# A change to a kernel

A Trainium2 kernel in Tile for eight cores. Each change is traced through the code before it is run; then its result is given, and at the end why.

## The inputs

From the reference program:

~~~python
D_MODEL = 1024
BATCH = 1
SEQ = 1024
DEPTH = 1
CHUNK = 64
N_MEM = 256
HGRN_HEADS = 4
HGRN_DK = 128
HGRN_DV = 128
HGRN_QK = HGRN_HEADS * HGRN_DK
HGRN_WIDTH = HGRN_HEADS * HGRN_DV
SB_HEADS = 8
SB_HEAD_DIM = 64
SB_WIDTH = SB_HEADS * SB_HEAD_DIM
SB_BLOCK = 128
XATTN_HEADS = 4
XATTN_HEAD_DIM = D_MODEL // XATTN_HEADS
D_FF = ((8 * D_MODEL // 3 + 255) // 256) * 256
EPS = 1e-6
IN_SIZES = (HGRN_QK, HGRN_QK, HGRN_WIDTH, HGRN_WIDTH, SB_WIDTH, SB_WIDTH, SB_WIDTH)
IN_OFFSETS = tuple(int(v) for v in np.cumsum(IN_SIZES)[:-1])
D_IN = int(sum(IN_SIZES))
kernel_name = 'hybrid_hgrn2_stickbreaking_xattn_block'
_drawn_inputs = setup_float32
def setup_float32(seed: int = 0) -> dict:
    key = jax.random.key(0)
    ks = jax.random.split(key, 20)
    def w(k, shape, fan_in):
        return jax.random.normal(k, shape, jnp.float32) * fan_in ** -0.5
    def gain(k, shape):
        return 1.0 + 0.02 * jax.random.normal(k, shape, jnp.float32)
    return dict(
        x=jax.random.normal(ks[0], (BATCH, SEQ, D_MODEL), jnp.float32),
        mem=jax.random.normal(ks[1], (BATCH, N_MEM, D_MODEL), jnp.float32),
        g_mix=gain(ks[2], (DEPTH, D_MODEL)),
        w_in=w(ks[3], (DEPTH, D_MODEL, D_IN), D_MODEL),
        lb_table=0.5 * jax.random.normal(ks[4], (DEPTH + 1, HGRN_QK), jnp.float32),
        g_hgrn=gain(ks[5], (DEPTH, HGRN_WIDTH)),
        w_gate=w(ks[6], (DEPTH, D_MODEL, 2 * D_MODEL), D_MODEL),
        w_proj_a=w(ks[7], (DEPTH, HGRN_WIDTH, D_MODEL), HGRN_WIDTH),
        w_proj_b=w(ks[8], (DEPTH, SB_WIDTH, D_MODEL), SB_WIDTH),
        w_out=w(ks[9], (DEPTH, D_MODEL, D_MODEL), D_MODEL),
        g_xattn=gain(ks[10], (DEPTH, D_MODEL)),
        g_mem=gain(ks[11], (DEPTH, D_MODEL)),
        w_xq=w(ks[12], (DEPTH, D_MODEL, D_MODEL), D_MODEL),
        w_xkv=w(ks[13], (DEPTH, D_MODEL, 2 * D_MODEL), D_MODEL),
        w_xo=w(ks[14], (DEPTH, D_MODEL, D_MODEL), D_MODEL),
        g_ffn=gain(ks[15], (DEPTH, D_MODEL)),
        w_ffn_in=w(ks[16], (DEPTH, D_MODEL, 2 * D_FF), D_MODEL),
        w_ffn_out=w(ks[17], (DEPTH, D_FF, D_MODEL), D_FF),
        g_final=gain(ks[18], (D_MODEL,)),
    )
def setup_float32(seed=0):
    import zlib
    import numpy as np
    out = dict(_drawn_inputs(seed))
    spreads = {}
    factors = {'g_mix': 4.231,
     'lb_table': 2.915,
     'g_hgrn': 8.0,
     'g_xattn': 8.0,
     'g_mem': 8.0,
     'g_ffn': 14.431,
     'g_final': 8.453}
    for name, (base, spread) in spreads.items():
        noise = np.random.default_rng([zlib.crc32(name.encode()), seed]).standard_normal(out[name].shape)
        drawn = base * np.exp(spread * noise) if base else spread * noise
        out[name] = __import__('jax').numpy.asarray(drawn.astype(out[name].dtype))
    for name, factor in factors.items():
        out[name] = (out[name] * factor).astype(out[name].dtype)
    return out
def setup_inputs():
    return {k: jnp.asarray(v).astype(jnp.bfloat16) for k, v in setup_float32(0).items()}
~~~

## The kernel

This version passes the check below. Parts that the changes do not touch are left out, as marked.

~~~python
import numpy as np
from concourse import mybir
import concourse.bass as bass
from concourse.libnrt import PhysicalAddress, get_dma_mask_from_physical, logical_to_physical_core_id
BF = mybir.dt.bfloat16
HF = mybir.dt.float16
F32 = mybir.dt.float32
U16 = mybir.dt.uint16
AF = mybir.ActivationFunctionType
ALU = mybir.AluOpType
AX = mybir.AxisListType
RG = [list(range(8))]
EPS = 1e-6
CORES = ("core_a", "core_b", "hbm")
def input_shard_spec():
    return {"w_gate": (None, None, CORES)}
def _consts():
    i = np.arange(128)
    eye = (i[:, None] == i[None, :]).astype(np.float32)
    later = -(i[:, None] >= i[None, :]).astype(np.float32)
    neg = -np.ones((128, 128), np.float32)
    pos = np.ones((128, 128), np.float32)
# ... lines 23 to 32 left out
def kernel(tc, ins, outs):
# ... lines 34 to 36 left out
    V, S, G, T = nc.vector, nc.scalar, nc.gpsimd, nc.tensor
# ... lines 38 to 41 left out
    def load(out, in_, eng=None, depth=4):
        d = (eng or nc.sync).dma_start(out=out, in_=in_)
        if len(window) >= depth:
            tc.add_manual_dep(d.ins, window[-depth].ins.name, sync_dep, reason="prefetch window")
        window.append(d)
        return d
    def after(a, b):
        tc.add_manual_dep(a.ins, b.ins.name, order_dep, reason="order")
        return a
# ... lines 51 to 55 left out
    ):
        rot = tc.sbuf_pool(name="rot", bufs=2)
        rp = rot.__enter__()
        def bank():
            return pp.tile([128, 512], F32, name="bank", tag="bank")
        def zbank():
            return pq.tile([128, 512], F32, name="zbank", tag="z")
        tables = []
        def table(*prev):
            t = S.preload_act_table_set("natural_log_exp_and_others")
            for p in prev:
                after(t, p)
            tables.append(t)
        def after_table(a):
            return after(a, tables[-1])
        table()
        def at(name, shape, dt, off):
            return wp.tile(shape, dt, name=name, offset=off)
        def c4(ap):
            return ap.rearrange("p (c t) -> p c t", t=128)
        x_sb = []
        xin = ins["x"][0]
        wi = ins["w_in"][0].rearrange("(k p) n -> p k n", p=128)
        def load_x(j):
            t = at("x%d" % j, [128, 1024], BF, 2048 * j)
            x_sb.append(t)
            return load(t[:], xin[j * 128:(j + 1) * 128, :], depth=8)
        def load_rows(w, nm, step):
            v = ins[nm][0].rearrange("(k p) n -> p k n", p=128)
            for k in range(0, v.shape[1], step):
                load(w[:, k:k + step, :], v[:, k:k + step, :])
        cb = kp.tile([128, 768], HF, name="cb")
        ident, later, neg, _, strict, fill = (cb[:, i * 128:(i + 1) * 128] for i in range(6))
        idb = kp.tile([128, 128], BF, name="idb")
        gr = kp.tile([32, 128], BF, name="gr")
        lr = kp.tile([2, 128], BF, name="lr")
        oneb = kp.tile([128, 128], BF, name="oneb")
        V.memset(oneb[:], 1.0)
        G.affine_select(idb[:], oneb[:], [[-1, 128]], ALU.is_equal, 0.0, base=0, channel_multiplier=1)
        load_x(0)
        load_x(1)
        nc.scalar.dma_start(out=lr[:], in_=ins["lb_table"][:, bass.ds(nc.scalar.partition_id() % 4 * 128, 128)])
        def load_gain(i):
            nm = ("g_mix", "g_xattn", "g_mem", "g_ffn")[i]
            nc.sync.dma_start(out=gr[8 * i:8 * i + 8, :], in_=ins[nm][0].rearrange("(k p) -> k p", p=128))
        pid = nc.partition_id()
        half = pid // 4
        head = pid % 4
        load_gain(0)
        load_x(2)
        load_x(3)
        load_gain(1)
        load_gain(2)
        load_gain(3)
        ws = at("ws", [128, 8, 192], BF, 32768)
        for i in range(3):
            ws_l = load(ws[:, :, i * 64:(i + 1) * 64], wi[:, :, bass.ds(pid * 64 + (2048 + 512 * i), 64)], depth=8)
        for j in range(4, 8):
            after(load_x(j), ws_l)
        wh = [at("wh%d" % i, [128, 8, 128], BF, 38912 + 2048 * i) for i in range(4)]
        for i, c0 in enumerate((512, 0, 1536, 1024)):
            load(wh[i][:], wi[:, :, bass.ds(head * 128 + c0, 128)])
            if i == 2:
                load(cb[:], cb_d[:])
        wg = at("wg", [128, 8, 256], BF, 55296)
        load(wg[:], ins["w_gate"][0].rearrange("(k p) n -> p k n", p=128))
        ghb = kp.tile([128, 128], BF, name="ghb")
        load(ghb[:], ins["g_hgrn"][0:1, bass.ds(head * 128, 128)].to_broadcast([128, 128]))
        cm = kp.tile([128, 1024], U16, name="cm")
        load(cm[:], cm_d[:])
        eps = kp.tile([128, 1], F32, name="eps")
        V.memset(eps[:], EPS)
        ones32 = kp.tile([128, 128], F32, name="ones32")
        V.memset(ones32[:], 1.0)
        pos_t = kp.tile([128, 128], HF, name="pos_t")
        V.memset(pos_t[:], 1.0)
        pos = pos_t[:]
        zo = kp.tile([128, 2], F32, name="zo")
        V.memset(zo[:, 0:1], 0.0)
        V.memset(zo[:, 1:2], 1.0)
        jm = kp.tile([128, 1], F32, name="jm")
        V.tensor_copy(jm[:], zo[:, bass.ds(half, 1)])
        ss = kp.tile([128, 10], F32, name="ss")
        rs = kp.tile([128, 10], F32, name="rs")
        V.memset(ss[:], 0.0)
        gain = kp.tile([128, 34], F32, name="gain")
        g_mix, g_xat, g_mem, g_ffn = (gain[:, 8 * i:8 * i + 8] for i in range(4))
        lbm = kp.tile([128, 1], F32, name="lbm")
        lbe = kp.tile([128, 2], F32, name="lbe")
        lbs = kp.tile([128, 1], F32, name="lbs")
        lb2 = kp.tile([128, 2], F32, name="lb2")
        nom = kp.tile([128, 1], F32, name="nom")
        gx16 = kp.tile([128, 8], F32, name="gx16")
        rs_own = kp.tile([128, 4], F32, name="rs_own")
        lb0, lb1 = lb2[:, 0:1], lb2[:, 1:2]
        def exchange(dst, src, pattern, repeat=False, stream=None):
            with tc.collective(replica_groups=RG, shared_outs=[dst], sems=1, stream=stream) as cc:
                (recv,) = cc.sems
                kw = {"repeat": pattern} if repeat else {"rearrange": pattern}
                inc = cc.remote_dma_broadcast_einops(dst, src, remote_sem=recv, **kw)
                cc.wait_inc(recv, inc, acquire=[dst])
                return cc.last_trigger
        A2A = "R p S f -> S p R f"
        ALL = "R p f -> S p R f"
        hT = at("hT", [128, 8, 1024], BF, 16384)
        ws2 = at("ws2", [128, 8, 192], HF, 35840)
        wh2 = [at("wh2_%d" % i, [128, 8, 128], HF, 47104 + 2048 * i) for i in range(4)]
        wg2 = at("wg2", [128, 8, 256], HF, 59392)
        rsb = at("rsb", [128, 1024], F32, 96768)
        kT = at("kT", [64, 1024], HF, 72192)
        qT = at("qT", [64, 1024], HF, 74240)
        vv = at("vv", [128, 8, 64], HF, 76288)
        def scaled(dst, src, eng, g=None):
            g = g_mix if g is None else g
            return eng.tensor_tensor(dst, src, g.unsqueeze(2).to_broadcast(list(dst.shape)), op=ALU.mult)
        def turn(j):
            for g2 in range(2):
                tp = (pp if g2 else pq).tile([128, 4, 128], BF, name="tp", tag="bank" if g2 else "z")
                for k in range(4):
                    T.transpose(tp[:, k, :], x_sb[j][:, (g2 * 4 + k) * 128:(g2 * 4 + k + 1) * 128], idb[:])
                dst = hT[:, g2 * 4:g2 * 4 + 4, j * 128:(j + 1) * 128]
                if g2 == 0 or j in (5, 7):
                    V.tensor_copy(dst, tp[:])
                else:
                    S.activation(dst, tp[:], AF.Copy)
        gram = [None, None]
        def squares(j, eng):
            if eng is T:
                if j < 2:
                    gram[j] = pp.tile([128, 2, 128], F32, name="gram", tag="bank")
                g_ = gram[j % 2][:, j // 2, :]
                t = slice(j * 128, j * 128 + 128)
                for k in range(8):
                    T.matmul(g_, hT[:, k, t], hT[:, k, t], start=(k == 0), stop=(k == 7))
                gd = rp.tile([128, 128], F32, name="gd", tag="sqc")
                V.scalar_tensor_tensor(gd[:], g_, 1.0, idb[:], op0=ALU.mult, op1=ALU.mult, accum_out=ss[:, j:j + 1])
            elif eng is S:
                sq = rp.tile([128, 1024], BF, name="sq", tag="hx")
                S.activation(sq[:], x_sb[j][:], AF.Square, accum_out=ss[:, j:j + 1])
            else:
                sq = rp.tile([128, 1024], BF, name="sqd", tag="sqd", bufs=1)
                V.scalar_tensor_tensor(sq[:], x_sb[j][:], 1.0, x_sb[j][:], op0=ALU.mult, op1=ALU.mult,
                                       accum_out=ss[:, j:j + 1])
        dgs = {}
        def rs_a(h4):
            c = slice(h4 * 4, h4 * 4 + 4)
            after_table(S.activation(rs[:, c], ss[:, c], AF.Ln, scale=1.0 / 1024, bias=eps[:]))
            r_ = S.activation(rs[:, c], rs[:, c], AF.Exp, scale=-0.5)
            dgs[h4] = rp.tile([128, 4, 128], HF, name="dg", tag="ma")
            V.tensor_tensor(dgs[h4][:], idb[:].unsqueeze(1).to_broadcast([128, 4, 128]),
                            rs[:, c].unsqueeze(2).to_broadcast([128, 4, 128]), op=ALU.mult)
            return r_
        def rs_b(h4):
            rb = bank()
            T.matmul(rb[:], pos, dgs[h4][:].rearrange("p a t -> p (a t)"), start=True, stop=True)
            S.activation(rsb[:, h4 * 512:h4 * 512 + 512], rb[:], AF.Copy)
        def sb_qk(hf):
            c = slice(hf * 512, hf * 512 + 512)
            qk = zbank()
            for k in range(8):
                T.matmul(qk[:], ws2[:, k, 0:128], hT[:, k, c], start=(k == 0), stop=(k == 7))
            return qk
        def qk_out(hf, qk):
            c = slice(hf * 512, hf * 512 + 512)
            V.scalar_tensor_tensor(qT[:, c], qk[0:64, :], 0.125, rsb[0:64, c], op0=ALU.mult, op1=ALU.mult)
            V.tensor_tensor(kT[:, c], qk[64:128, :], rsb[64:128, c], op=ALU.mult)
        def sb_v(hf):
            vb = zbank()
            for j in range(4):
                for k in range(8):
                    T.matmul(vb[:, j * 64:(j + 1) * 64], hT[:, k, (hf * 4 + j) * 128:(hf * 4 + j + 1) * 128],
                             ws2[:, k, 128:192], start=(k == 0), stop=(k == 7))
            return vb
        def v_out(hf, vb):
            V.tensor_tensor(vv[:, hf * 4:hf * 4 + 4, :], vb[:, 0:256].rearrange("p (j d) -> p j d", d=64),
                            rs[:, hf * 4:hf * 4 + 4].unsqueeze(2).to_broadcast([128, 4, 64]), op=ALU.mult)
        snd_g = kp.tile([128, 8, 2, 128], HF, name="snd_g", tag="x2")
        gbs = {}
        def gates(hf, i, k0=0, k1=8):
            gb = gbs[hf, i] = gbs.get((hf, i)) or bank()
            for k in range(k0, k1):
                T.matmul(gb[:], wg2[:, k, i * 128:(i + 1) * 128], hT[:, k, hf * 512:hf * 512 + 512],
                         start=(k == 0), stop=(k == 7))
        def gates_out(hf, i):
            S.activation(snd_g[:, hf * 4:hf * 4 + 4, i, :], c4(gbs[hf, i][:]), AF.Copy)
        EN = mybir.EngineType
        hand = tc.manual_schedule(engines={EN.PE, EN.Activation, EN.DVE})
        hand.__enter__()
        turn(0)
        turn(1)
        turn(2)
        gp = pq.tile([128, 34], BF, name="gp", tag="z")
        T.transpose(gp[:, 0:32], gr[:], idb[0:32, 0:32])
        T.transpose(gp[:, 32:34], lr[:], idb[0:2, 0:2])
        V.tensor_copy(gain[:], gp[:])
        squares(0, T)
        turn(3)
        squares(3, S)
        squares(1, T)
        squares(2, T)
        scaled(ws2[:, 0:3, :], ws[:, 0:3, :], G, g_mix[:, 0:3])
        scaled(ws2[:, 3:8, :], ws[:, 3:8, :], V, g_mix[:, 3:8])
        squares(4, S)
        V.tensor_tensor(lbm[:], gain[:, 32:33], gain[:, 33:34], op=ALU.max)
        V.tensor_scalar(lbe[:], gain[:, 32:34], lbm[:], None, op0=ALU.subtract)
        rs_a(0)
        lbx = after_table(S.activation(lbe[:], lbe[:], AF.Exp, accum_out=lbs[:]))
        squares(5, S)
        qk0 = sb_qk(0)
        turn(4)
        rs_b(0)
        vb0 = sb_v(0)
        squares(6, S)
        turn(5)
        turn(6)
        turn(7)
        squares(7, S)
        last_rs = rs_a(1)
        qk_out(0, qk0)
        v_out(0, vb0)
        scaled(wh2[0][:], wh[0][:], G)
        scaled(wg2[:, 0:4, :], wg[:, 0:4, :], G, g_mix[:, 0:4])
        scaled(wg2[:, 4:8, :], wg[:, 4:8, :], G, g_mix[:, 4:8])
        qk1 = sb_qk(1)
        rs_b(1)
        vb1 = sb_v(1)
        qk_out(1, qk1)
        scaled(wh2[1][:], wh[1][:], V)
        v_out(1, vb1)
        V.tensor_copy(rs_own[:], rs[:, bass.ds(half * 4, 4)])
        V.reciprocal(lbs[:], lbs[:])
        V.tensor_scalar_mul(lb2[:], lbe[:], lbs[:])
        V.tensor_scalar_mul(nom[:], lb2[:, 1:2], -1.0)
        scaled(wh2[2][:], wh[2][:], G)
        V.tensor_scalar_mul(gx16[:], g_xat, 1.0 / 16)
        mem_sb = at("mem_sb", [128, 2, 1024], BF, 7168)
        w_kv = at("w_kv", [128, 8, 2, 128], BF, 67584)
        load(mem_sb[:], ins["mem"][0].rearrange("(a p) d -> p a d", p=128))
        wkv_v = ins["w_xkv"][0].rearrange("(k p) (b n) -> p k b n", p=128, b=2)
        for b in range(2):
            load(w_kv[:, :, b, :], wkv_v[:, :, b, bass.ds(pid * 128, 128)])
        w_pa = at("w_pa", [128, 4, 1024], BF, 122880)
        w_pb = at("w_pb", [128, 4, 1024], BF, 131072)
        load_rows(w_pa, "w_proj_a", 1)
        load_rows(w_pb, "w_proj_b", 1)
        fp, qp, ip = bank(), bank(), bank()
        def h_cols(dst, i):
            for k in range(8):
                T.matmul(dst[:], wh2[i][:, k, :], hT[:, k, bass.ds(half * 512, 512)], start=(k == 0), stop=(k == 7))
        def h_rows(dst, i):
            for c in range(4):
                h_rows_of(dst, i, c)
        def h_rows_of(dst, i, c):
            for k in range(8):
                T.matmul(dst[:, c * 128:(c + 1) * 128], hT[:, k, bass.ds(half * 512 + c * 128, 128)], wh2[i][:, k, :],
                         start=(k == 0), stop=(k == 7))
        fs = at("fs", [128, 512], F32, 100864)
# ... lines 313 to 320 left out
        gs = at("gs", [128, 4, 128], HF, 114176)
        rsb_own = rsb[:, bass.ds(half * 512, 512)]
        own4 = rs_own[:].unsqueeze(2).to_broadcast([128, 4, 128])
        pieces = []
# ... lines 325 to 327 left out
        for kb in range(7, -1, -1):
            for hf in (1, 0):
                q0, q1 = max(512 * hf, 128 * kb), 512 * hf + 512
                if q0 < q1:
                    order.append((kb, hf, q0, q1))
        ofs = [77312, 86528]
        def soft(fn, *deps):
            for d_ in (last_rs, lbx):
                after(fn, d_)
            softs.append(fn)
        def piece(n):
            kb, hf, q0, q1 = order[n]
            W = q1 - q0
            diag = q0 == 128 * kb
            zp = zbank()
            T.matmul(zp[:, 0:W], kT[:, kb * 128:(kb + 1) * 128], qT[:, q0:q1], start=True, stop=True)
            lbf = at("lbf%d_%d" % (kb, hf), [128, W], HF, ofs[0])
            ofs[0] += 2 * W
            soft(S.activation(lbf[:], zp[:, 0:W], AF.Softplus))
            if diag:
                G.tensor_tensor(lbf[:, 0:128], lbf[:, 0:128], strict, op=ALU.mult)
            pieces.append((kb, hf, q0, q1, W, diag, lbf, tot.get(hf)))
            if kb > 0:
                tot[hf] = (lbf, q0) if hf not in tot else (at("tot%d_%d" % (kb, hf), [128, W], HF, ofs[1]), q0)
                if tot[hf][0] is not lbf:
                    ofs[1] += 2 * W
        def running(n):
            kb, hf, q0, q1, W, diag, lbf, old = pieces[n]
            if old is None or kb == 0:
                return
            t = sums[n]
            o0 = old[1] - q0
            V.tensor_tensor(t[:, o0:W], lbf[:, o0:W], old[0][:], op=ALU.add)
            if o0:
                V.tensor_copy(t[:, 0:o0], lbf[:, 0:o0])
        sums = {}
        def piece_(n):
            piece(n)
            sums[n] = tot[order[n][1]][0] if order[n][0] > 0 else None
# ... lines 367 to 395 left out
        A = at("A", [128, 4, 128], HF, 12288)
# ... lines 397 to 406 left out
        def t_f32(name):
            if name == "dv0":
                return at(name, [128, 512], F32, 109056)
            if name == "dl":
                return at(name, [128, 512], F32, 102912)
            return wp.tile([128, 512], F32, name=name, tag="dl", bufs=3, offset=49152)
        def t_hf(name):
            return wp.tile([128, 512], HF, name=name, tag="el", bufs=5, offset=2048)
        dvs, evs, zts, sps = {}, {}, {}, {}
        MS = (64, 32, 16, 8, 4, 2, 1, 0)
        def pairs(ap, m):
            return c4(ap).rearrange("p c (n two m) -> p c n two m", two=2, m=m)
        def diffs(li, E):
            m = MS[li]
            dvs[li] = t_f32("dv" if li else "dv0")
            b5 = b[:].rearrange("p (n two m) -> p n two m", two=2, m=m)
            d5 = dvs[li][:].rearrange("p (n two m) -> p n two m", two=2, m=m)
            ref = b5[:, :, 0, m - 1:m].to_broadcast([128, 256 // m, m])
            E.tensor_tensor(d5[:, :, 0, :], ref, b5[:, :, 0, :], op=ALU.subtract)
            E.tensor_tensor(d5[:, :, 1, :], b5[:, :, 1, :], ref, op=ALU.subtract)
        def decays(li):
            evs[li] = t_hf("ev")
            after_table(S.activation(evs[li][:], dvs[li][:], AF.Exp))
        def operands(li):
            m = MS[li]
            zts[li] = wp.tile([128, 512], HF, name="zt", tag="zt", bufs=2, offset=13312)
            for i0, o in ((0, kh), (1, qh)):
                V.tensor_tensor(pairs(zts[li][:], m)[:, :, :, i0, :], pairs(evs[li][:], m)[:, :, :, i0, :],
                                o[:].rearrange("p c (n two m) -> p c n two m", two=2, m=m)[:, :, :, i0, :], op=ALU.mult)
        def level(li):
            sps[li] = bank()
            for c in range(4):
                cc_ = slice(c * 128, (c + 1) * 128)
                l_, r_ = (zts[li][:, cc_], zts[li][:, cc_]) if MS[li] else (kh[:, c, :], qh[:, c, :])
                T.matmul(sps[li][:, cc_], l_, r_, start=True, stop=True)
        def keep_level(li):
            if li < 2:
                m = MS[li]
                for r in range(0, 128, 2 * m):
                    S.copy(A[r:r + m, :, r + m:r + 2 * m], c4(sps[li][:])[r:r + m, :, r + m:r + 2 * m])
                return
            mk = cm[:, li * 128:(li + 1) * 128].unsqueeze(1).to_broadcast([128, 4, 128])
            V.copy_predicated(A[:], mk, c4(sps[li][:]))
        oacc = [zbank(), zbank()]
        first = [True, True]
        exps = []
        pzs, aws = {}, {}
        def logits(n):
            kb, hf, q0, q1, W, diag, lbf, old = pieces[n]
            pz = pzs[n] = zbank()
            T.matmul(pz[:, 0:W], kT[:, kb * 128:(kb + 1) * 128], qT[:, q0:q1], start=True, stop=False)
            if old is not None:
                T.matmul(pz[:, old[1] - q0:W], neg, old[0][:], start=False, stop=False, skip_group_check=True)
            if diag:
                T.matmul(pz[:, 0:128], ident, fill, start=False, stop=False, skip_group_check=True)
            T.matmul(pz[:, 0:W], later, lbf[:], start=False, stop=True)
        def weights(n):
            W = pieces[n][4]
            aws[n] = wp.tile([128, 512], HF, name="aw", tag="aw", bufs=2, offset=119136)
            exps.append(after_table(S.activation(aws[n][:, 0:W], pzs[n][:, 0:W], AF.Exp)))
        def values(n):
            kb, hf, q0, q1, W, diag, lbf, old = pieces[n]
            T.matmul(oacc[hf][0:64, q0 - 512 * hf:q1 - 512 * hf], vv[:, kb, :], aws[n][:, 0:W],
                     start=first[hf], stop=(kb == 0), skip_group_check=True)
            first[hf] = False
        gates(0, 0)
        after_table(S.activation(spf[:], spf[:], AF.Exp, scale=-1.0))
        V.tensor_scalar(kh[:], c4(spf[:]), nom[:], lb1, op0=ALU.mult, op1=ALU.add)
        after_table(S.activation(lf[:], spf[:], AF.Ln, scale=lb1, bias=lb0))
        after_table(S.activation(spq[:], spq[:], AF.Exp, scale=-1.0))
        logits(0)
        logits(1)
# ... lines 479 to 508 left out
        tk2 = pp.tile([128, 4, 128], HF, name="tk2", tag="bank")
# ... lines 510 to 561 left out
        gate = kp.tile([128, 16, 128], HF, name="gate")
# ... lines 563 to 569 left out
        xT = kp.tile([128, 8, 128], BF, name="xT")
# ... lines 571 to 576 left out
        after_table(S.activation(spg[:], spg[:], AF.Ln, bias=ones32[:, 0:1]))
        after_table(S.activation(spg[:], spg[:], AF.Exp, scale=-1.0))
        G.tensor_tensor(gs[:], c4(gn[:]), c4(spg[:]), op=ALU.mult)
        G.tensor_tensor(gs[:], gs[:], ghb[:].unsqueeze(1).to_broadcast([128, 4, 128]), op=ALU.mult)
# ... lines 581 to 583 left out
        keep_level(5)
        V.tensor_scalar_mul(stb[0][:], rcv_st[:, bass.ds(head, 1), :].rearrange("p a t -> p (a t)"), jm[:])
        for c in range(1, 4):
            V.scalar_tensor_tensor(stb[c][:], stb[0][:], pre[:, c - 1:c], st[c - 1][:], op0=ALU.mult, op1=ALU.add)
        keep_level(6)
        weights(7)
        values(6)
        keep_level(7)
        ob = bank()
        for c in range(4):
            T.matmul(ob[:, c * 128:(c + 1) * 128], qb[:, c, :], stb[c][:], start=(c == 0), stop=False,
                     skip_group_check=True)
        for c in range(4):
            T.matmul(ob[:, c * 128:(c + 1) * 128], A[:, c, :], vh[:, c, :], start=False, stop=(c == 3),
                     skip_group_check=True)
        oss = kp.tile([128, 4], F32, name="oss")
        ors = kp.tile([128, 4], F32, name="ors")
        for c in range(4):
            osq = rp.tile([128, 128], BF, name="osq", tag="osq")
            S.activation(osq[:], ob[:, c * 128:(c + 1) * 128], AF.Square, accum_out=oss[:, c:c + 1])
        after_table(S.activation(ors[:], oss[:], AF.Ln, scale=1.0 / 128, bias=eps[:]))
        last_ors = S.activation(ors[:], ors[:], AF.Exp, scale=-0.5)
        logits(8)
        values(7)
        weights(8)
        logits(9)
        ya = at("ya", [128, 4, 128], HF, 121184)
        for c in range(4):
            V.scalar_tensor_tensor(ya[:, c, :], ob[:, c * 128:(c + 1) * 128], ors[:, c:c + 1], gs[:, c, :],
                                   op0=ALU.mult, op1=ALU.mult)
        values(8)
        weights(9)
        ty = pp.tile([128, 4, 128], HF, name="ty", tag="bank")
# ... lines 617 to 628 left out
        mT = kp.tile([128, 8, 256], BF, name="mT")
        for a in range(2):
            for g2 in range(2):
                tm = (pp if g2 else pq).tile([128, 4, 128], BF, name="tm", tag="bank" if g2 else "z")
                for k in range(4):
                    T.transpose(tm[:, k, :], mem_sb[:, a, (g2 * 4 + k) * 128:(g2 * 4 + k + 1) * 128], idb[:])
                V.tensor_copy(mT[:, g2 * 4:g2 * 4 + 4, a * 128:(a + 1) * 128], tm[:])
        for a in range(2):
            sq = rp.tile([128, 1024], BF, name="sq", tag="hx")
            S.activation(sq[:], mem_sb[:, a, :], AF.Square, accum_out=ss[:, 8 + a:9 + a])
        exps.append(after_table(S.activation(rs[:, 8:10], ss[:, 8:10], AF.Ln, scale=1.0 / 1024, bias=eps[:])))
        exps.append(after_table(S.activation(rs[:, 8:10], rs[:, 8:10], AF.Exp, scale=-0.5)))
        logits(10)
        values(9)
        weights(10)
        rs_row = kp.tile([128, 128], HF, name="rs_row")
        V.tensor_copy(rs_row[:], rsb[:, bass.ds(pid * 128, 128)])
        def gate_in(a):
            gv = gate[:, a * 8:a * 8 + 8, :]
            V.tensor_tensor(gv, gv, rs_row[:].unsqueeze(1).to_broadcast([128, 8, 128]), op=ALU.mult)
        dgm = rp.tile([128, 2, 128], HF, name="dgm", tag="ma")
        V.tensor_tensor(dgm[:], idb[:].unsqueeze(1).to_broadcast([128, 2, 128]),
                        rs[:, 8:10].unsqueeze(2).to_broadcast([128, 2, 128]), op=ALU.mult)
        gate_in(0)
        gate_in(1)
# ... lines 654 to 658 left out
        V.tensor_copy(snd_yb[:, 4:8, :], c4(oacc[1][0:64, :]))
        S.activation(snd_yb[:, 0:4, :], c4(oacc[0][0:64, :]), AF.Copy)
        sig_table = S.preload_act_table_set("sigmoid_and_others")
        for e in exps:
            after(sig_table, e)
        rcv_yb = kp.tile([64, 8, 128], HF, name="rcv_yb", tag="t4")
        yb_sent = exchange(rcv_yb[:], snd_yb[:], A2A, stream="yb")
        yaT = kp.tile([128, 4, 128], HF, name="yaT")
# ... lines 667 to 674 left out
        def load_in(u, off):
            n = min(4, 22 - 4 * u)
            wi_ = at("f_in%d" % u, [128, 8, 2, n * 128], BF, off)
            st_ = 2 if u < 2 else 4
            for b_ in range(2):
                for k in range(0, 8, st_):
                    load(wi_[:, k:k + st_, b_, :], fv[:, k:k + st_, b_, u * 512:u * 512 + n * 128])
            ffn.append([n, wi_, None])
        def load_out(u, off):
            n = ffn[u][0]
            wo_ = ffn[u][2] = at("f_out%d" % u, [128, n, 1024], BF, off)
            for i in range(n):
                d = load(wo_[:, i, :], fo[:, 4 * u + i, :])
                if u == 0 and i == 0:
                    tc.add_manual_dep(d.ins, yb_sent.ins.name, sync_dep, reason="exchange first")
# ... lines 690 to 693 left out
        rsm = rp.tile([128, 256], F32, name="rsm", tag="sqc")
# ... lines 695 to 702 left out
        snd_kv = kp.tile([128, 512], HF, name="snd_kv")
# ... lines 704 to 707 left out
        def gate_on(a):
            gv = gate[:, a * 8:a * 8 + 8, :]
            sg = S.activation(gv, gv, AF.Sigmoid)
            after(sg, sig_table)
            return sg
# ... lines 713 to 715 left out
        ybT = kp.tile([128, 4, 128], HF, name="ybT")
# ... lines 717 to 732 left out
        mT2 = rp.tile([128, 8, 128], HF, name="mT2", tag="mT2", bufs=1)
        mb = rp.tile([128, 8, 128], HF, name="mb", tag="mb", bufs=1)
        for g2, sl, p in proj(w_pa, 4, yaT):
            V.tensor_tensor(mb[:, sl, :], p, gate[:, sl, :], op=ALU.mult)
        for g2, sl, p in proj(w_pb, 4, ybT):
            ma = rp.tile([128, 4, 128], HF, name="ma", tag="ma")
            V.tensor_tensor(ma[:], p, gate[:, 8 + g2 * 4:12 + g2 * 4, :], op=ALU.mult)
            V.tensor_tensor(mT2[:, sl, :], ma[:], mb[:, sl, :], op=ALU.add)
        for k in range(4, 8):
            V.tensor_scalar_mul(w_qv[:, k, :], w_q[:, k, :], gx16[:, k:k + 1])
# ... lines 743 to 745 left out
        class Norm:
            def __init__(self, column=False):
                self.ssp = zbank()
                self.n = 1 if column else 128
                self.rs = rp.tile([128, self.n], F32, name="rsc", tag="rsc%d" % self.n)
                self.sq = []
            def square(self, xs):
                sq = rp.tile([128, 4, 128], BF, name="sqc", tag="sqc")
                S.activation(sq[:], xs, AF.Square)
                self.sq.append(sq)
            def total(self):
                for i in range(8):
                    sq = self.sq[i // 4][:, i % 4, :]
                    l_, r_ = (sq, pos[:, 0:1]) if self.n == 1 else (pos, sq)
                    T.matmul(self.ssp[:, 0:self.n], l_, r_, start=(i == 0), stop=(i == 7))
                after_table(S.activation(self.rs[:], self.ssp[:, 0:self.n], AF.Ln, scale=1.0 / 1024, bias=eps[:]))
                after_table(S.activation(self.rs[:], self.rs[:], AF.Exp, scale=-0.5))
            def all(self, n):
                return self.rs[:].unsqueeze(1).to_broadcast([128, n, 128])
        def residual(src, old, oldg, g, x_, xg_, nrm):
            for g2, sl, p in src:
                for i in range(4):
                    n = g2 * 4 + i
                    V.scalar_tensor_tensor(xg_[:, n, :], p[:, i, :], g[:, n:n + 1], oldg[:, n, :], op0=ALU.mult, op1=ALU.add)
                V.tensor_tensor(x_[:, sl, :], p, old[:, sl, :], op=ALU.add)
                nrm.square(x_[:, sl, :])
        x1h = kp.tile([128, 8, 128], HF, name="x1h", tag="t2")
        n2 = Norm(True)
        for g2, sl, p in proj(w_o, 8, mT2):
            V.tensor_tensor(x1h[:, sl, :], p, xT[:, sl, :], op=ALU.add)
            n2.square(x1h[:, sl, :])
        x1f = kp.tile([128, 8, 128], F32, name="x1f", tag="xg")
        G.tensor_tensor(x1f[:], x1h[:], g_ffn.unsqueeze(2).to_broadcast([128, 8, 128]), op=ALU.mult)
        qx = at("qx", [128, 8, 128], HF, 4096)
        pr = rp.tile([128, 4, 256], HF, name="pr", tag="mT2", bufs=1)
        mx = kp.tile([128, 4], F32, name="mx")
        sm = kp.tile([128, 4], F32, name="sm")
        pT = kp.tile([128, 4, 2, 128], HF, name="pT", tag="t4")
        oT = at("oT", [128, 8, 128], HF, 6144)
        qbk = {}
        scs = []
        def part(bk, w, rhs, g2, kh_, ns=range(4)):
            for n in ns:
                for k in range(kh_ * 4, kh_ * 4 + 4):
                    T.matmul(bk[g2][:, n * 128:(n + 1) * 128], w[:, k, (g2 * 4 + n) * 128:(g2 * 4 + n + 1) * 128],
                             rhs[:, k, :], start=(k == 0 and n == 0), stop=(k == 7), skip_group_check=True)
        def q_out(hd):
            m_ = slice(hd * 2, hd * 2 + 2)
            (S.copy if hd == 3 else V.tensor_copy)(qx[:, m_, :], c4(qbk[hd][:])[:, 0:2, :])
        def query(hd, kh_):
            if kh_ == 0:
                qbk[hd] = zbank()
            for n in range(2):
                for k in range(kh_ * 4, kh_ * 4 + 4):
                    T.matmul(qbk[hd][:, n * 128:(n + 1) * 128], w_qv[:, k, (hd * 2 + n) * 128:(hd * 2 + n + 1) * 128],
                             x1h[:, k, :], start=(k == 0 and n == 0), stop=(k == 7), skip_group_check=True)
        def score(hd):
            scs.append((zbank if hd == 1 else bank)())
            sc = scs[hd][:, 0:256]
            for kk in range(2):
                T.matmul(sc, qx[:, 2 * hd + kk, :], kv[:, 2 * hd + kk, 0:256], start=(kk == 0), stop=(kk == 1))
        def divide(hd):
            h1 = slice(hd, hd + 1)
            V.reciprocal(sm[:, h1], sm[:, h1])
            V.tensor_scalar_mul(pr[:, hd, :], pr[:, hd, :], sm[:, h1])
        def turn_back(g2):
            tpp = pq.tile([128, 4, 128], HF, name="tpp", tag="z")
            for i in range(2):
                for nb in range(2):
                    T.transpose(tpp[:, i * 2 + nb, :], pr[:, g2 * 2 + i, nb * 128:(nb + 1) * 128], ident)
            (V.tensor_copy if g2 else S.copy)(pT[:, g2 * 2:g2 * 2 + 2, :, :].rearrange("p a b t -> p (a b) t"), tpp[:])
        def heads_out(g2):
            op4 = bank()
            for i in range(4):
                mm = g2 * 4 + i
                for nb in range(2):
                    T.matmul(op4[:, i * 128:(i + 1) * 128], kv[:, mm, 256 + nb * 128:384 + nb * 128], pT[:, mm // 2, nb, :],
                             start=(nb == 0), stop=(nb == 1))
            (V.tensor_copy if g2 else S.copy)(oT[:, g2 * 4:g2 * 4 + 4, :], c4(op4[:]))
        def peak(hd):
            h1 = slice(hd, hd + 1)
            V.tensor_reduce(mx[:, h1], scs[hd][:, 0:256], axis=AX.X, op=ALU.max,
                            negate=True)
            V.tensor_scalar_mul(mx[:, h1], mx[:, h1], n2.rs[:])
        def spread(hd):
            h1 = slice(hd, hd + 1)
            after_table(S.activation(pr[:, hd, :], scs[hd][:, 0:256], AF.Exp, bias=mx[:, h1],
                                     scale=n2.rs[:], accum_out=sm[:, h1]))
# ... lines 834 to 873 left out
        def xo_out():
            for g2 in range(2):
                part(xbk, w_xo, oT, g2, 1)
                yield g2, slice(g2 * 4, g2 * 4 + 4), c4(xbk[g2][:])
# ... lines 878 to 880 left out
        x2g = kp.tile([128, 8, 128], HF, name="x2g")
        x2b = kp.tile([128, 8, 128], HF, name="x2b", tag="x2")
# ... lines 883 to 887 left out
        gfb = kp.tile([128, 1024], BF, name="gfb")
        load(gfb[:], ins["g_final"][:].unsqueeze(0).to_broadcast([128, 1024]))
        h3 = kp.tile([128, 8, 128], HF, name="h3", tag="t4")
        yacc = [zbank(), zbank(), zbank()]
        cols = [slice(0, 512), slice(512, 896), slice(896, 1024)]
        gbk, hids = {}, {}
        def f_in(u, steps):
            n, wi_, _ = ffn[u]
            if u not in gbk:
                gbk[u] = (bank(), zbank())
            for kk, bsel in steps:
                dst = gbk[u][bsel]
                for i in range(n):
                    for k in range(kk * 4, kk * 4 + 4):
                        T.matmul(dst[:, i * 128:(i + 1) * 128], wi_[:, k, bsel, i * 128:(i + 1) * 128],
                                 (x2g if u == 0 else h3)[:, k, :], start=(k == 0 and i == 0), stop=(k == 7),
                                 skip_group_check=True)
        def glu(u):
            w_ = ffn[u][0] * 128
            gb, ub = gbk[u]
            sl_ = rp.tile([128, 512], HF, name="silu", tag="silu")
            hids[u] = at("hid%d" % u, [128, 512], BF, 24576 + 1024 * u)
            if u == 0:
                gsc = rp.tile([128, 512], F32, name="gsc", tag="hx")
                usc = rp.tile([128, 512], F32, name="usc", tag="hx")
                V.tensor_tensor(c4(gsc[:]), c4(gb[:]), n3.all(4), op=ALU.mult)
                V.tensor_tensor(c4(usc[:]), c4(ub[:]), n3.all(4), op=ALU.mult)
                gb, ub = gsc, usc
            silu = S.activation(sl_[:, 0:w_], gb[:, 0:w_], AF.Silu)
            V.tensor_tensor(hids[u][:, 0:w_], sl_[:, 0:w_], ub[:, 0:w_], op=ALU.mult)
            return silu
        def f_out(u, cs):
            n, _, wo_ = ffn[u]
            for c in cs:
                w_ = cols[c].stop - cols[c].start
                for i in range(n):
                    T.matmul(yacc[c][:, 0:w_], hids[u][:, i * 128:(i + 1) * 128], wo_[:, i, cols[c]],
                             start=False, stop=(u == 5 and i == n - 1), skip_group_check=True)
        f_in(0, ((0, 0), (0, 1), (1, 0)))
        n3.total()
        f_in(0, ((1, 1),))
        for g2 in range(2):
            sl = slice(g2 * 4, g2 * 4 + 4)
            V.tensor_tensor(h3[:, sl, :], x2g[:, sl, :], n3.all(4), op=ALU.mult)
        for k in range(8):
            c = (0, 0, 0, 0, 1, 1, 1, 2)[k]
            o_ = k * 128 - cols[c].start
            T.matmul(yacc[c][:, o_:o_ + 128], x2b[:, k, :], ident, start=(o_ == 0), stop=False, skip_group_check=True)
        glu(0)
        every = at("every", [128, 7, 1032], U16, 49152)
        G.memset(every[:], 0)
        straight = ((0, 0), (1, 0), (0, 1), (1, 1))
        for u in range(1, 6):
            f_in(u, straight)
            last_silu = glu(u)
            f_out(u - 1, (0,))
        table(last_silu)
        pay = [at("pay%d" % i, [128, w_], U16, 139264 + o_) for i, (w_, o_) in enumerate(((512, 0), (384, 1024), (136, 1792)))]
        psum = pay[2][:, 128:136].bitcast(F32)
        V.memset(psum[:, 3:4], 0.0)
        def leave(c):
            w_ = cols[c].stop - cols[c].start
            V.tensor_tensor(pay[c][:, 0:w_].bitcast(HF), yacc[c][:, 0:w_], gfb[:, cols[c]], op=ALU.mult)
            fsq = rp.tile([128, 512], BF, name="fsq", tag="sqc")
            S.activation(fsq[:, 0:w_], yacc[c][:, 0:w_], AF.Square, accum_out=psum[:, c:c + 1])
        f_out(5, (0,))
        leave(0)
        for c in (1, 2):
            for u in range(6):
                f_out(u, (c,))
            leave(c)
        ftot = kp.tile([128, 8], F32, name="ftot")
        frs = kp.tile([128, 8], F32, name="frs")
        out_v = outs[0][0].rearrange("(r p) d -> p r d", p=128)
        yof = at("yof", [128, 8, 1024], BF, 96768)
        def scales(c, src):
            V.tensor_reduce(ftot[:, c], src, axis=AX.X, op=ALU.add)
            after_table(S.activation(frs[:, c], ftot[:, c], AF.Ln, scale=1.0 / 1024, bias=eps[:]))
            after_table(S.activation(frs[:, c], frs[:, c], AF.Exp, scale=-0.5))
        with tc.collective(replica_groups=RG, shared_outs=[every[:]], sems=1, stream="out") as cc:
            (recv,) = cc.sems
            for arm in tc.SwitchCoreId([mybir.EngineType.Pool]):
                rank = arm.logical % 8
                first_ = arm.logical - rank
                to = [logical_to_physical_core_id(first_ + r, arm.node_id_4, trn_type="TRN2") for r in range(8)]
                masks = [get_dma_mask_from_physical(to[r], to[0]) for r in range(8)]
                if rank:
                    pa = PhysicalAddress.from_phys(to[0])
                    for c, (a, b_) in enumerate(((0, 512), (512, 896), (896, 1032))):
                        cc.remote_dma(every[:, rank - 1, a:b_], pay[c][:], remote_sem=recv, pid=pa.pnc,
                                      routing_id=pa.rid, dma_engine_mask=masks[rank])
                else:
                    cc.wait_entry_barrier(synchronizes=[every[:]])
                    cc.wait_inc(recv, 3 * sum(m.bit_count() for m in masks[1:]), acquire=[every[:]])
        scales(slice(0, 1), psum)
        for c, (a, b_) in enumerate(((0, 512), (512, 896), (896, 1024))):
            V.tensor_scalar_mul(yof[:, 0, a:b_], pay[c][:, 0:b_ - a].bitcast(HF), frs[:, 0:1])
        nc.sync.dma_start(out=out_v[:, 0, :], in_=yof[:, 0, :])
        scales(slice(1, 8), every[:, :, 1024:1032].bitcast(F32))
        for r in range(1, 8):
            if r in (2, 5):
                S.activation(yof[:, r, :], every[:, r - 1, 0:1024].bitcast(HF), AF.Copy, scale=frs[:, r:r + 1])
            else:
                V.tensor_scalar_mul(yof[:, r, :], every[:, r - 1, 0:1024].bitcast(HF), frs[:, r:r + 1])
# ... lines 992 to 996 left out
~~~

## The check

Each version is built for the chip and then run in the instruction-level simulator with its race detector on. The run must end, and the outputs must be finite and agree with the reference within bounds. A version can fail by a data race, a semaphore race, a deadlock, NaN or inf, wrong values, a read of memory that it has not written, or a refusal by the build. The simulator fills memory that was never written with NaN and refuses most reads of bytes that still belong to an earlier tile. Tile gives a tile its slot at its first write; tiles of one tag take their slots in the order in which the code first writes them, while other ready work may be reordered; a deadlock over slots is found when the kernel is built.

## Change 1, to the kernel above

~~~diff
--- before.py
+++ after.py
@@ -98,18 +98,20 @@
         def load_gain(i):
             nm = ("g_mix", "g_xattn", "g_mem", "g_ffn")[i]
             nc.sync.dma_start(out=gr[8 * i:8 * i + 8, :], in_=ins[nm][0].rearrange("(k p) -> k p", p=128))
+        load_gain(0)
+        load_x(2)
+        load_x(3)
         pid = nc.partition_id()
         half = pid // 4
         head = pid % 4
-        load_gain(0)
-        load_x(2)
-        load_x(3)
         load_gain(1)
         load_gain(2)
         load_gain(3)
         ws = at("ws", [128, 8, 192], BF, 32768)
-        for i in range(3):
-            ws_l = load(ws[:, :, i * 64:(i + 1) * 64], wi[:, :, bass.ds(pid * 64 + (2048 + 512 * i), 64)], depth=8)
+        for k in (0, 4):
+            for i in range(3):
+                ws_l = load(ws[:, k:k + 4, i * 64:(i + 1) * 64],
+                            wi[:, k:k + 4, bass.ds(pid * 64 + (2048 + 512 * i), 64)], depth=8)
         for j in range(4, 8):
             after(load_x(j), ws_l)
         wh = [at("wh%d" % i, [128, 8, 128], BF, 38912 + 2048 * i) for i in range(4)]
@@ -155,6 +157,12 @@
                 inc = cc.remote_dma_broadcast_einops(dst, src, remote_sem=recv, **kw)
                 cc.wait_inc(recv, inc, acquire=[dst])
                 return cc.last_trigger
+        exps = []
+        def inverse_rms(dst, mean_square):
+            l_ = after_table(S.activation(dst, mean_square, AF.Ln, bias=eps[:]))
+            e_ = after_table(S.activation(dst, dst, AF.Exp, scale=-0.5))
+            exps.extend((l_, e_))
+            return e_
         A2A = "R p S f -> S p R f"
         ALL = "R p f -> S p R f"
         hT = at("hT", [128, 8, 1024], BF, 16384)
@@ -174,7 +182,7 @@
                 for k in range(4):
                     T.transpose(tp[:, k, :], x_sb[j][:, (g2 * 4 + k) * 128:(g2 * 4 + k + 1) * 128], idb[:])
                 dst = hT[:, g2 * 4:g2 * 4 + 4, j * 128:(j + 1) * 128]
-                if g2 == 0 or j in (5, 7):
+                if g2 == 0 or j == 7:
                     V.tensor_copy(dst, tp[:])
                 else:
                     S.activation(dst, tp[:], AF.Copy)
@@ -188,19 +196,18 @@
                 for k in range(8):
                     T.matmul(g_, hT[:, k, t], hT[:, k, t], start=(k == 0), stop=(k == 7))
                 gd = rp.tile([128, 128], F32, name="gd", tag="sqc")
-                V.scalar_tensor_tensor(gd[:], g_, 1.0, idb[:], op0=ALU.mult, op1=ALU.mult, accum_out=ss[:, j:j + 1])
+                V.scalar_tensor_tensor(gd[:], g_, 1.0 / 1024, idb[:], op0=ALU.mult, op1=ALU.mult, accum_out=ss[:, j:j + 1])
             elif eng is S:
                 sq = rp.tile([128, 1024], BF, name="sq", tag="hx")
-                S.activation(sq[:], x_sb[j][:], AF.Square, accum_out=ss[:, j:j + 1])
+                S.activation(sq[:], x_sb[j][:], AF.Square, scale=1.0 / 32, accum_out=ss[:, j:j + 1])
             else:
                 sq = rp.tile([128, 1024], BF, name="sqd", tag="sqd", bufs=1)
-                V.scalar_tensor_tensor(sq[:], x_sb[j][:], 1.0, x_sb[j][:], op0=ALU.mult, op1=ALU.mult,
+                V.scalar_tensor_tensor(sq[:], x_sb[j][:], 1.0 / 1024, x_sb[j][:], op0=ALU.mult, op1=ALU.mult,
                                        accum_out=ss[:, j:j + 1])
         dgs = {}
         def rs_a(h4):
             c = slice(h4 * 4, h4 * 4 + 4)
-            after_table(S.activation(rs[:, c], ss[:, c], AF.Ln, scale=1.0 / 1024, bias=eps[:]))
-            r_ = S.activation(rs[:, c], rs[:, c], AF.Exp, scale=-0.5)
+            r_ = inverse_rms(rs[:, c], ss[:, c])
             dgs[h4] = rp.tile([128, 4, 128], HF, name="dg", tag="ma")
             V.tensor_tensor(dgs[h4][:], idb[:].unsqueeze(1).to_broadcast([128, 4, 128]),
                             rs[:, c].unsqueeze(2).to_broadcast([128, 4, 128]), op=ALU.mult)
@@ -243,33 +250,36 @@
         hand.__enter__()
         turn(0)
         turn(1)
-        turn(2)
         gp = pq.tile([128, 34], BF, name="gp", tag="z")
         T.transpose(gp[:, 0:32], gr[:], idb[0:32, 0:32])
         T.transpose(gp[:, 32:34], lr[:], idb[0:2, 0:2])
         V.tensor_copy(gain[:], gp[:])
         squares(0, T)
+        turn(2)
         turn(3)
         squares(3, S)
         squares(1, T)
         squares(2, T)
-        scaled(ws2[:, 0:3, :], ws[:, 0:3, :], G, g_mix[:, 0:3])
-        scaled(ws2[:, 3:8, :], ws[:, 3:8, :], V, g_mix[:, 3:8])
+        scaled(ws2[:, 0:2, :], ws[:, 0:2, :], V, g_mix[:, 0:2])
+        scaled(ws2[:, 2:4, :], ws[:, 2:4, :], G, g_mix[:, 2:4])
+        for k in (4, 5):
+            S.activation(ws2[:, k, :], ws[:, k, :], AF.Copy, scale=g_mix[:, k:k + 1])
+        scaled(ws2[:, 6:8, :], ws[:, 6:8, :], V, g_mix[:, 6:8])
+        qk0 = sb_qk(0)
         squares(4, S)
+        rs_a(0)
         V.tensor_tensor(lbm[:], gain[:, 32:33], gain[:, 33:34], op=ALU.max)
         V.tensor_scalar(lbe[:], gain[:, 32:34], lbm[:], None, op0=ALU.subtract)
-        rs_a(0)
         lbx = after_table(S.activation(lbe[:], lbe[:], AF.Exp, accum_out=lbs[:]))
-        squares(5, S)
-        qk0 = sb_qk(0)
+        squares(5, V)
         turn(4)
-        rs_b(0)
-        vb0 = sb_v(0)
         squares(6, S)
         turn(5)
+        rs_b(0)
         turn(6)
+        squares(7, S)
         turn(7)
-        squares(7, S)
+        vb0 = sb_v(0)
         last_rs = rs_a(1)
         qk_out(0, qk0)
         v_out(0, vb0)
@@ -449,7 +459,6 @@
             V.copy_predicated(A[:], mk, c4(sps[li][:]))
         oacc = [zbank(), zbank()]
         first = [True, True]
-        exps = []
         pzs, aws = {}, {}
         def logits(n):
             kb, hf, q0, q1, W, diag, lbf, old = pieces[n]
@@ -600,9 +609,8 @@
         ors = kp.tile([128, 4], F32, name="ors")
         for c in range(4):
             osq = rp.tile([128, 128], BF, name="osq", tag="osq")
-            S.activation(osq[:], ob[:, c * 128:(c + 1) * 128], AF.Square, accum_out=oss[:, c:c + 1])
-        after_table(S.activation(ors[:], oss[:], AF.Ln, scale=1.0 / 128, bias=eps[:]))
-        last_ors = S.activation(ors[:], ors[:], AF.Exp, scale=-0.5)
+            S.activation(osq[:], ob[:, c * 128:(c + 1) * 128], AF.Square, scale=128.0 ** -0.5, accum_out=oss[:, c:c + 1])
+        inverse_rms(ors[:], oss[:])
         logits(8)
         values(7)
         weights(8)
@@ -635,9 +643,8 @@
                 V.tensor_copy(mT[:, g2 * 4:g2 * 4 + 4, a * 128:(a + 1) * 128], tm[:])
         for a in range(2):
             sq = rp.tile([128, 1024], BF, name="sq", tag="hx")
-            S.activation(sq[:], mem_sb[:, a, :], AF.Square, accum_out=ss[:, 8 + a:9 + a])
-        exps.append(after_table(S.activation(rs[:, 8:10], ss[:, 8:10], AF.Ln, scale=1.0 / 1024, bias=eps[:])))
-        exps.append(after_table(S.activation(rs[:, 8:10], rs[:, 8:10], AF.Exp, scale=-0.5)))
+            S.activation(sq[:], mem_sb[:, a, :], AF.Square, scale=1.0 / 32, accum_out=ss[:, 8 + a:9 + a])
+        inverse_rms(rs[:, 8:10], ss[:, 8:10])
         logits(10)
         values(9)
         weights(10)
@@ -751,15 +758,14 @@
                 self.sq = []
             def square(self, xs):
                 sq = rp.tile([128, 4, 128], BF, name="sqc", tag="sqc")
-                S.activation(sq[:], xs, AF.Square)
+                S.activation(sq[:], xs, AF.Square, scale=1.0 / 32)
                 self.sq.append(sq)
             def total(self):
                 for i in range(8):
                     sq = self.sq[i // 4][:, i % 4, :]
                     l_, r_ = (sq, pos[:, 0:1]) if self.n == 1 else (pos, sq)
                     T.matmul(self.ssp[:, 0:self.n], l_, r_, start=(i == 0), stop=(i == 7))
-                after_table(S.activation(self.rs[:], self.ssp[:, 0:self.n], AF.Ln, scale=1.0 / 1024, bias=eps[:]))
-                after_table(S.activation(self.rs[:], self.rs[:], AF.Exp, scale=-0.5))
+                inverse_rms(self.rs[:], self.ssp[:, 0:self.n])
             def all(self, n):
                 return self.rs[:].unsqueeze(1).to_broadcast([128, n, 128])
         def residual(src, old, oldg, g, x_, xg_, nrm):
@@ -949,7 +955,7 @@
             w_ = cols[c].stop - cols[c].start
             V.tensor_tensor(pay[c][:, 0:w_].bitcast(HF), yacc[c][:, 0:w_], gfb[:, cols[c]], op=ALU.mult)
             fsq = rp.tile([128, 512], BF, name="fsq", tag="sqc")
-            S.activation(fsq[:, 0:w_], yacc[c][:, 0:w_], AF.Square, accum_out=psum[:, c:c + 1])
+            S.activation(fsq[:, 0:w_], yacc[c][:, 0:w_], AF.Square, scale=1.0 / 32, accum_out=psum[:, c:c + 1])
         f_out(5, (0,))
         leave(0)
         for c in (1, 2):
@@ -962,8 +968,7 @@
         yof = at("yof", [128, 8, 1024], BF, 96768)
         def scales(c, src):
             V.tensor_reduce(ftot[:, c], src, axis=AX.X, op=ALU.add)
-            after_table(S.activation(frs[:, c], ftot[:, c], AF.Ln, scale=1.0 / 1024, bias=eps[:]))
-            after_table(S.activation(frs[:, c], frs[:, c], AF.Exp, scale=-0.5))
+            inverse_rms(frs[:, c], ftot[:, c])
         with tc.collective(replica_groups=RG, shared_outs=[every[:]], sems=1, stream="out") as cc:
             (recv,) = cc.sems
             for arm in tc.SwitchCoreId([mybir.EngineType.Pool]):
~~~

### Trace

1. The diff in order, without judgement:
   - Hunk 1: `load_gain(0)`, `load_x(2)` and `load_x(3)` move above `pid`; the three `ws` loads become six, split by `k` in (0, 4).
   - Hunk 2: `exps = []` moves up; new helper `inverse_rms`.
   - Hunk 3: `turn(5)` with `g2 == 1` goes to `S`.
   - Hunk 4: `squares` scales by 1/1024 or 1/32; `rs_a` calls the helper.
   - Hunk 5: new order of `turn`, `gp`, `ws2` scaling, `qk0`, `rs_b(0)`, `vb0`; `squares(5, V)` uses tag "sqd".
   - Hunk 6: old `exps = []` removed.
   - Hunks 7 to 11: the means move into the squares for `oss`, `ss[:, 8:10]`, `Norm`, `psum`, and `scales`; `last_ors` disappears.

2. Loads. Does the split cover `ws`? For k=0, i=0..2: `ws[:, 0:4, 0:64]`, `64:128`, `128:192`; for k=4 the same with `4:8`. Source `wi[:, k:k+4, ...]` has the same shape [128, 4, 64]. All 8x192 elements are written once. `window` holds x0..x3 (4 entries) before `ws`. The fifth `ws` load sees length 8 and is tied to x0, the sixth to x1; then `load_x(4)` sees 10 entries and is tied to x2. Every edge points backward, and `after(load_x(j), ws_l)` is an order edge to an earlier load. `pid` is still defined before its first use in the `ws` loop. No cycle appears.

3. Scale arithmetic. Is each 1/N applied exactly once? The Trainium skill's ScalarE page gives `func(scale * in + bias)`, so Square with 1/32 gives x²/1024. `squares` T: `(g_ * 1/1024) * idb`, summed, gives the mean; the V form gives `(x/1024)*x`. All three write means into `ss`, and `rs_a` no longer scales. Attention norm: `128.0 ** -0.5` squared is 1/128, and Ln lost 1/128. Memory rows: 1/32 against 1024 columns. `Norm.square` scales and `total` sums the eight 128-row blocks, 1024 values, into a mean. `leave` scales each of three column groups; `psum` columns 0..2 plus the zeroed column 3 are reduced in `scales`. The remote payload carries already scaled sums from every core but core 0, and core 0 applies the same `scales` to slots 0 and 1..7. No visible producer is left unscaled. The power-of-two factors leave bfloat16 rounding of the squares alone; 1/128 changes only the unread `osq` copy's rounding. Values stay correct.

4. `inverse_rms` reads `eps`, memset earlier on V. `after_table` uses `tables[-1]` at call time: for `rs_a` that is the first natural_log_exp load; for `scales` it is the one made by `table(last_silu)`. The Exp now also has the edge. `exps` exists before the first `rs_a`, and additions made before the `sig_table` loop are activations written earlier. So `after(sig_table, e)` still points backward. Entries added later are not seen by that loop. No cycle.

5. Does anything still read `last_ors`? The printed lines only assign it. Lines left out could use it, but the diff shows no other change there; the verdict rests on the printed lines.

6. `ws2` scaling. Slices: V 0:2, G 2:4, S for k=4 and 5, V 6:8: all eight, each once. `S.activation(..., AF.Copy, scale=g_mix[:, k:k + 1])` takes a [128,1] fp32 scale, which the ScalarE page permits as a per-partition pointer. `ws` is SBUF bf16, `ws2` SBUF fp16, so G touches no PSUM. `gain` is written by `V.tensor_copy(gain[:], gp[:])` before them in program order, and Tile adds the cross-engine waits. `sb_qk(0)` follows all four writers and reads k=0..7; `sb_v` reads columns 128:192 from the same tile later. Ordered.

7. Could the hand order make a circular wait over "z" slots? New first-write order: t0, t1, gp, t2, t3, qk0, t4, t5, t6, t7, vb0, then qk1, vb1. `qk0` is live until `qk_out(0)`, which comes after `turn(7)`. Live at once: t0..t3 free after their copies; from t4 on, `qk0` plus one turning tile, and at the end `qk0` plus `vb0`. That is two. The old order had `qk0`, `vb0` and a turning tile live across `turn(5)` to `turn(7)`, three. If slots were fixed by rotation, a reuse of `qk0`'s slot by a turn tile would hang; Tile takes slots from a free pool, so held `qk0` does not block others. Peak need falls.

8. "bank" slots. `squares(0, T)` now allocates `gram[0]` before `turn(2)`. Sequence: tp0, tp1, gram0, tp2, tp3, gram1, then tp4, tp5, rs_b bank, tp6, tp7. Live at once: gram0, gram1 and one tile at most; `squares(2, T)` ends gram0 before `turn(4)`. Before, gram0 and gram1 also coexisted. `squares(2, T)` uses `gram[0][:, 1, :]` with start; the skill says start clears bits of the bank, not data, and the j=0 group had already stopped and been read. Closed.

9. Hand-order data flow. Each `squares(j, T)` needs `hT` columns j: `turn(0)` precedes `squares(0)`, `turn(1)` and `turn(2)` precede `squares(1)` and `squares(2)`. `rs_a(0)` reads `ss[:, 0:4]`, written by squares 0, 3, 1, 2, all earlier. `rs_a(1)` reads 4..7: S, V, S, S, all earlier. `rs_b(0)` follows the DVE write of `dgs[0]`; `qk_out(0)` follows `rs_b(0)`; `sb_v(0)` reads `hT` columns 0..511 after four turns. `lbe` is written by V before `lbx`. Program order is a sequential schedule, so three in-order engines cannot form a data cycle.

10. New tile "sqd": [128, 1024] bf16, 2 KiB with bufs=1, in `rp`, first used here. `squares(5, V)` reads only SBUF `x_sb[5]` for both inputs, same start quadrant, and writes `ss[:, 5:6]`. Could space run out? The `wp` end is at least 139264+1792+272 = 141328 bytes, but hidden tiles prevent a total. Growth is 2 KiB; this stays the residual doubt.

11. Forecast: no race, circular wait or wrong factor was found. The riskiest new access is the ScalarE write of `ws2[:, 4:6]` read by PE in `sb_qk(0)`, closed by its place before `qk0` and Tile's dependency tracking. The remaining risks are the 2 KiB and an unseen reader of `last_ors`. A pass is expected.

Verdict before the run: it passes the check (chance of passing: 85 in 100).

### Result

The version passed the check.

## Why change 1 passed

A near version was refused by the build:

~~~text
AssertionError: tensor_scalar on nc.gpsimd: op0=add and op1=pow must each be one of bypass, add, subtract, mult, max, min, is_equal, is_gt, is_ge, is_le, is_lt, the Pool engine's TENSOR_SCALAR op set (neuron-cc: NCC_IXCG966 "Instruction engine check failed (Pool)"; a bit-vector op pair is a Vector-engine-only form there, NCC_IBIR766). not_equal and the bit-vector ops run on nc.vector.tensor_scalar; divide, pow, mod and abs_max on neither engine's tensor_scalar
~~~

From that version to this one:

~~~diff
--- before.py
+++ after.py
@@ -158,6 +158,10 @@
                 cc.wait_inc(recv, inc, acquire=[dst])
                 return cc.last_trigger
+        exps = []
         def inverse_rms(dst, mean_square):
-            return G.tensor_scalar(dst, mean_square, EPS, -0.5, op0=ALU.add, op1=ALU.pow)
+            l_ = after_table(S.activation(dst, mean_square, AF.Ln, bias=eps[:]))
+            e_ = after_table(S.activation(dst, dst, AF.Exp, scale=-0.5))
+            exps.extend((l_, e_))
+            return e_
         A2A = "R p S f -> S p R f"
         ALL = "R p f -> S p R f"
@@ -277,5 +281,5 @@
         turn(7)
         vb0 = sb_v(0)
-        rs_a(1)
+        last_rs = rs_a(1)
         qk_out(0, qk0)
         v_out(0, vb0)
@@ -339,5 +343,5 @@
         ofs = [77312, 86528]
         def soft(fn, *deps):
-            for d_ in (lbx,):
+            for d_ in (last_rs, lbx):
                 after(fn, d_)
             softs.append(fn)
@@ -456,5 +460,4 @@
         oacc = [zbank(), zbank()]
         first = [True, True]
-        exps = []
         pzs, aws = {}, {}
         def logits(n):
@@ -943,6 +946,7 @@
         for u in range(1, 6):
             f_in(u, straight)
-            glu(u)
+            last_silu = glu(u)
             f_out(u - 1, (0,))
+        table(last_silu)
         pay = [at("pay%d" % i, [128, w_], U16, 139264 + o_) for i, (w_, o_) in enumerate(((512, 0), (384, 1024), (136, 1792)))]
         psum = pay[2][:, 128:136].bitcast(F32)
~~~

The easiest place to break was the new shared helper `inverse_rms`: five uses now go through it, so an engine that cannot perform the operation stops the whole build. The near version wrote `G.tensor_scalar(dst, mean_square, EPS, -0.5, op0=ALU.add, op1=ALU.pow)`. Its message refuses `op1=pow`, because the Pool engine's `tensor_scalar` takes only a listed set of operations, and adds that `pow` runs on neither engine's `tensor_scalar`. That rule comes from the message.

The version that passed keeps the root on ScalarE: `S.activation(dst, mean_square, AF.Ln, bias=eps[:])`, then `AF.Exp` with `scale=-0.5`, so the refused instruction is never made.

Returning to Ln and Exp makes these roots depend on the loaded table again, and the other changed lines serve that. `after_table` ties both to the current load, `last_rs` in `soft` holds the Softplus work behind the root of `rs_a(1)`, `exps` holds `sig_table` behind earlier ones, and `table(last_silu)` reloads before `scales`.

The values agree because 1/N moved whole into each producer: `scale=1.0 / 32` squares to 1/1024, `128.0 ** -0.5` squares to 1/128, and the two Vector forms carry `1.0 / 1024`.

On a chip. No chip run of this version is shown, and a pass in the simulator leaves that open.

The trace in hindsight. The forecast was right. Steps 3 and 4 decided it: one factor per mean, and table edges that point backward.

Step 2 holds on a recount: with x0 to x3 in `window`, the fifth `ws` load sees 4 + 4 = 8 entries and is tied to x0, the sixth sees 9 and is tied to x1, and `load_x(4)` sees 10, where `window[-8]` is index 2, x2.

Step 3 is false in "1/128 changes only the unread `osq` copy's rounding". The factor `128.0 ** -0.5` is not a power of two, so the scaled input is rounded in fp32 before it is squared, and the sums in `oss`, which are read, change in their rounding too. That difference is of fp32 rounding size, and the version passed.

Step 5 rested on left-out lines for `last_ors`, and step 10 on an unformed space total. The pass settles both for the build.

To carry over. When a helper moves an operation to another engine, check its operation against that engine's permitted set; when it stays on ScalarE, check that each Ln and Exp is ordered against the table loads, and that a factor moved out of it reaches every producer once.
